# A change to a kernel

A Trainium2 kernel in raw Bass. Each change is traced through the code before it is run; then its result is given, and at the end why.

## The inputs

From the reference program:

~~~python
D_MODEL = 1024
BATCH = 1
SEQ = 256
DEPTH = 1
N_MEM = 256
D_MIX = D_MODEL
N_HEADS_A = 8
N_KV_A = 2
HEAD_DIM_A = 64
GQA_GROUP = N_HEADS_A // N_KV_A
WINDOW = 128
BLOCK = 128
NUM_BUCKETS = 32
MAX_EXACT = NUM_BUCKETS // 2
MAX_DISTANCE = 128
N_HEADS_B = 4
HEAD_DIM_B = 128
CHUNK = 128
CONV_WIDTH = 4
N_HEADS_X = 4
HEAD_DIM_X = D_MODEL // N_HEADS_X
N_GROUPS = 4
EXPERTS_PER_GROUP = 8
N_EXPERTS = N_GROUPS * EXPERTS_PER_GROUP
TOP_K = 2
D_EXPERT = 512
EPS = 1e-6
NEG_INF = -1e30
W_A_Q = N_HEADS_A * HEAD_DIM_A
W_A_KV = N_KV_A * HEAD_DIM_A
W_B = N_HEADS_B * HEAD_DIM_B
IN_WIDTHS = (W_A_Q, W_A_KV, W_A_KV, W_B, W_B, W_B, W_B, N_HEADS_B, N_HEADS_B)
D_IN = sum(IN_WIDTHS)
IN_SPLITS = tuple(int(c) for c in np.cumsum(IN_WIDTHS)[:-1])
kernel_name = 'hymba_swa_mlstm_hmoe_layer'
~~~

The reference program's inputs, by name, type and shape:

~~~text
x: float32 [1, 256, 1024]
mem: float32 [1, 256, 1024]
rel_bias_table: float32 [32, 8]
norm_mix: float32 [1, 1024]
w_in: float32 [1, 1024, 2824]
attn_sinks: float32 [1, 8]
conv_w: float32 [1, 4, 1, 1024]
conv_b: float32 [1, 1024]
gate_bias_i: float32 [1, 4]
gate_bias_f: float32 [1, 4]
mlstm_norm: float32 [1, 512]
w_out: float32 [1, 1024, 1024]
norm_cross: float32 [1, 1024]
norm_mem: float32 [1, 1024]
w_cq: float32 [1, 1024, 1024]
w_ck: float32 [1, 1024, 1024]
w_cv: float32 [1, 1024, 1024]
w_co: float32 [1, 1024, 1024]
norm_moe: float32 [1, 1024]
w_router_group: float32 [1, 1024, 4]
b_router_group: float32 [1, 4]
w_router_expert: float32 [1, 1024, 32]
b_router_expert: float32 [1, 32]
w_exp_gate: float32 [1, 32, 1024, 512]
w_exp_up: float32 [1, 32, 1024, 512]
w_exp_down: float32 [1, 32, 512, 1024]
norm_final: float32 [1024]
~~~

## The kernel

This version passes the check below. Parts that the changes do not touch are left out, as marked.

~~~python
from contextlib import ExitStack
import concourse.bass as bass
from concourse import mybir
F32 = mybir.dt.float32
I32 = mybir.dt.int32
ALU = mybir.AluOpType
ACT = mybir.ActivationFunctionType
AX_X = mybir.AxisListType.X
P = 128
T = 256
NT = T // P
D = 1024
KD = D // P
# ... lines 14 to 24 left out
RING = 6
# ... lines 26 to 28 left out
K_ID, K_TRIU, K_STRICT, K_MTS, K_MST, K_ONES, K_SLOT, K_RG, K_RE = (
    0, 128, 256, 384, 512, 640, 768, 896, 900)
K_ALL = 932
R_MIX, R_CROSS, R_MEM, R_MOE, R_MLSTM, R_CW, R_CB, R_ALL = 0, 8, 16, 24, 32, 36, 68, 76
B_ALL = 8 + 8 + 36
ORDER_OF_JOBS = """
    dve rows xT0a xT0b xT1a xT1b gates    act U0    dve bcum    act U1 bias    dve R0 R1
# ... lines 36 to 44 stand in the diff
        if word in ("dve", "act"):
# ... lines 46 to 56 stand in the diff
        out[name] = (bank, seen.get(bank, 0), last.get(bank))
        seen[bank] = seen.get(bank, 0) + 1
        freed[bank, by] = freed.get((bank, by), 0) + 1
        last[bank] = (by, freed[bank, by])
    return out, last
class Lane:
    def __init__(self, eng, chain):
        self.eng, self.chain, self.count, self.last = eng, chain, {}, None
    def did(self, ins, sem=None):
        sem = self.chain if sem is None else sem
        self.count[sem.name] = self.count.get(sem.name, 0) + 1
        ins.then_inc(sem, 1)
        self.last = (sem, self.count[sem.name])
    def settle(self):
        self.eng.wait_ge(*self.last)
def hymba_layer(nc, x, mem, rel_bias_table, w_in, w_out, w_cq, w_ck, w_cv, w_co, w_exp_gate, w_exp_up,
                w_exp_down, norm_final, vectors, biases, routers, const_tile, const_bands, out):
    jobs, last_of_bank = job_table()
    with ExitStack() as ctx:
        def sb(name, shape, dt=F32):
            return ctx.enter_context(nc.sbuf_tensor(name, shape, dt))
        def sem(name):
            return ctx.enter_context(nc.semaphore(name))
        ring = [sb(f"ring{i}", [P, 8, 512]) for i in range(RING)]
# ... lines 81 to 89 left out
        hT = take(2048).rearrange("p (k t) -> p k t", k=KD)
# ... lines 91 to 93 left out
        hmT = hvo_f[:, 0:2048].rearrange("p (k t) -> p k t", k=KD)
# ... lines 95 to 107 left out
        wg8 = take(64).rearrange("p (k c) -> p k c", k=KD)
        wr = take(8 * 36).rearrange("p (k c) -> p k c", k=KD)
        cst = take(K_ALL)
        vecs = take(R_ALL)
# ... lines 112 to 137 left out
        gbias, sinks, rbias = small[:, 0:8], small[:, 8:16], small[:, 16:52]
# ... lines 139 to 146 left out
        def c3(ap, a):
            return ap.rearrange("p (a b) -> p a b", a=a)
        ident = cst[:, K_ID:K_ID + 128]
        ones = cst[:, K_ONES:K_ONES + 128]
        def over(ap, n):
            return ap.unsqueeze(2).to_broadcast([ap.shape[0], ap.shape[1], n])
        def again(ap, m):
            return ap.unsqueeze(1).to_broadcast([ap.shape[0], m, ap.shape[1]])
        bank = [ctx.enter_context(nc.psum_tensor(f"bank{i}", [P, 512], F32)) for i in range(8)]
        skew = nc.dram_tensor("skew_dram", [HA, P, 384], F32, kind="Internal").ap()
        s_x = [sem(f"s_x{t}") for t in range(NT)]
        s_mem, s_rows, s_cst, s_small = sem("s_mem"), sem("s_rows"), sem("s_cst"), sem("s_small")
# ... lines 159 to 165 stand in the diff
        c_dve, c_act, c_pool, c_pe = sem("c_dve"), sem("c_act"), sem("c_pool"), sem("c_pe")
        s_mean, s_root = sem("s_mean"), sem("s_root")
# ... lines 168 to 179 left out
        s_sig, s_hb = sem("s_sig"), sem("s_hb")
        s_z, s_pe_a, s_pn = sem("s_z"), sem("s_pe_a"), sem("s_pn")
# ... lines 182 to 188 stand in the diff
            eng.wait_ge(s_filled[b], before + 1)
            return bank[b]
        def freed(name, by):
            assert (name, jobs[name][0], by) in JOBS
            return s_freed[jobs[name][0], by]
# ... lines 194 to 199 left out
        N_PL = len(places)
        HVO = 6
        gain_f = hvo_f[:, 0:1024]
        hT_f = hT.rearrange("p k t -> p (k t)")
        xe, gu = hT_f[:, 0:1024].rearrange("p (k s) -> p k s", k=KD), [hT_f[:, 1024:1536], hT_f[:, 1536:2048]]
# ... lines 205 to 217 left out
        lg, gx, gq, ohg, el, eq, oh1, oh2, sel, posr = (
            r3(36), r3(4), r3(4), r3(4), r3(32), r3(32), r3(32), r3(32), r3(32), r3(32))
        gmax, gsum, mr, e1, e2, rr, g1, g2 = (r3(1) for _ in range(8))
# ... lines 221 to 225 left out
        s_we = [[sem(f"s_we{i}_{h}") for h in range(2)] for i in range(N_PL)]
# ... lines 227 to 251 left out
        def load_half(sp, e, which, place, half):
# ... lines 253 to 255 left out
            dst = places[place % N_PL][:, 4 * half:4 * half + 4, :].rearrange("p a b -> p (a b)").rearrange("p (k n) -> p k n", k=k // 2)
            sp.dma_start(dst, src).then_inc(s_we[place % N_PL][half], 16)
        def reached(eng, sem_, n):
            if not isinstance(n, int) or n > 0:
                eng.wait_ge(sem_, n)
        ORDER = ((0, 0), (0, 1), (1, 0), (1, 1), (0, 2), (1, 2))
        LAP = N_PL // 2
        def moe_sync(sp):
            def load(pair, j, n, halves=(0, 1)):
# ... lines 265 to 277 stand in the diff
                    for half in range(2):
                        for jj in (j, j + 1):
                            if half == 0:
                                sem_, count = ((s_gu, 2 * G - 2), (s_down, G - 1), (s_gu, 2 * G - 1))[j // 2]
                                reached(sp, sem_, count)
# ... lines 283 to 285 left out
            with sp.Fori(1, 3) as r:
                for i in range(LAP):
                    one_pair(LAP * r + i + 1, LAP * r + i + 1, i)
            sp.wait_ge(s_cnt, 1)
            with sp.If(sp.value_load(cmaxi[0:1, 0:1], min_val=0, max_val=T) > SLOTS):
                with sp.Fori(1, BLOCKS) as blk:
                    sp.wait_ge(s_down, PAIRS * blk)
                    for j in range(6):
                        load(0, j, j)
                    with sp.Fori(0, 3) as r:
                        for i in range(LAP):
                            one_pair(PAIRS * blk + LAP * r + i + 1, LAP * r + i + 1, i)
                sp.wait_ge(s_down, PAIRS * BLOCKS - 1)
            sp.wait_ge(s_down, PAIRS - 1)
            sp.dma_start(gain_f, norm_final.partition_broadcast(P)).then_inc(s_gain, 16)
            for t in range(NT):
                for half in range(2):
                    cols = slice(half * 512, (half + 1) * 512)
# ... lines 304 to 311 stand in the diff
            did(nc.scalar.activation(rr, rr, ACT.Exp), s_route_e)
            def one_pair(G, blk, r=None, i=None, first=False):
                for e in range(2):
                    n = 2 * G + e + 1
                    act.wait_ge(s_gu, n)
                    act.wait_ge(s_t, n)
                    nc.scalar.copy(gu[e], bank[6][:, :]).then_inc(s_gue, 1)
                    act.wait_ge(s_t, n + 2)
                    g_t = bank[7][:, :].rearrange("p (f s) -> p f s", f=4)[:, :, 0:64]
                    nc.scalar.activation(E_f[e].rearrange("p (f s) -> p f s", f=4), g_t, ACT.Exp, scale=-1.0).then_inc(s_ee, 1)
                reached(act, s_down, G + 1)
                reached(act, s_comb, G)
                nc.scalar.copy(O[:, 0:512], bank[4][:, :])
                nc.scalar.copy(O[:, 512:1024], bank[5][:, :]).then_inc(s_o, 1)
            all_pairs(act, one_pair)
            nc.scalar.copy(mark[:, 0:1], ones[:, 0:1]).then_inc(s_all_o, 1)
            for t in range(NT):
                for half in range(2):
                    act.wait_ge(s_sum, 2 * t + half + 1)
                    cols = slice(half * 512, (half + 1) * 512)
                    did(nc.scalar.activation(xn[:, t, cols], x_sb[:, t, cols], ACT.Square, scale=D ** -0.5,
                                             accum_out=oms[:, 2 * t + half:2 * t + half + 1]), s_sq)
        def moe_pe(pe, open_job, close_job, transposes):
            pe.wait_ge(s_zero, 1)
            def clear_y(t):
                for i in (2 * t, 2 * t + 1):
# ... lines 338 to 358 stand in the diff
            nc.tensor.matmul(b[:, 0:32], strict, sel[:, 0, :], start=True, stop=True)
            nc.tensor.matmul(b[:, 32:64], ones, sel[:, 0, :], start=True, stop=False)
# ... lines 361 to 369 stand in the diff
                n = j if r is None else 6 * (i + 1) + j
                before = (10 if n % N_PL < 6 else 9) * blk
                lap = 0 if r is None else 3 * r
                pe.wait_ge(s_we[n % N_PL][half], 16 * (before + lap + n // N_PL + 1))
                return places[n % N_PL]
            def gather(G):
                reached(pe, s_pg, G + 1)
                for k in range(KD):
                    for t in range(NT):
                        mm = nc.tensor.matmul(bank[4 + k // 4][:, (k % 4) * P:(k % 4 + 1) * P], xn[:, t, k * P:(k + 1) * P],
                                              Pg[:, t, :], start=(t == 0), stop=(t == NT - 1))
                mm.then_inc(s_gat, 1)
            def gate_up(blk, r, i, e):
                for k in range(KD):
                    if k % 4 == 0:
                        w = [expert_half(blk, r, i, 2 * e + m, k // 4) for m in range(2)]
                    for half in range(2):
                        mm = nc.tensor.matmul(bank[6][64 * half:64 * half + 64, :], xe[:, k, 64 * e:64 * e + 64], w[half][:, k, :],
                                              start=(k == 0), stop=(k == KD - 1))
                mm.then_inc(s_gu, 1)
            def turn(G, e):
                reached(pe, s_gue, 2 * G + e + 1)
                reached(pe, s_h, 2 * G + e)
                for f in range(4):
                    mm = nc.tensor.transpose(bank[7][:, f * P:(f + 1) * P], gu[e][:, f * P:(f + 1) * P], ident)
                mm.then_inc(s_t, 1)
            def combine(t, half):
                return nc.tensor.matmul(bank[2 * t + half][:, :], ST[:, t * P:(t + 1) * P], O[:, half * 512:(half + 1) * 512],
# ... lines 398 to 400 left out
            def one_pair(G, blk, r=None, i=None, first=False):
# ... lines 402 to 406 left out
                turn(G, 0)
                gate_up(blk, r, i, 1)
                turn(G, 1)
                reached(pe, s_sg, G + 1)
                for t in range(NT):
                    mm = nc.tensor.transpose(bank[6][:, t * P:(t + 1) * P], Sg[:, t, :], ident)
# ... lines 413 to 422 left out
                for f in range(4):
                    if f % 2 == 0:
                        w = [expert_half(blk, r, i, 4 + e, f // 2)[:, :, :].rearrange("p a b -> p (a b)") for e in range(2)]
                    for half in range(2):
                        for e in range(2):
                            lo = f * 1024 + half * 512
                            mm = nc.tensor.matmul(bank[4 + half][64 * e:64 * e + 64, :], hE[e][:, f * 64:(f + 1) * 64],
# ... lines 430 to 433 left out
            pe.wait_ge(s_all_st, 1)
            for t in range(NT):
# ... lines 436 to 445 stand in the diff
            def wide(ap, n):
                return ap.to_broadcast([P, NT, n])
            def first_of(values, top, ranks, onehot):
                n = values.shape[2]
                tt(onehot, values, wide(top, n), ALU.is_equal)
                tt(onehot, onehot, again(ranks, NT), ALU.mult)
                did(V.tensor_reduce(mr, onehot, AX_X, ALU.max))
# ... lines 453 to 460 stand in the diff
            did(V.tensor_tensor(gx, lg[:, :, 0:4], wide(gmax, 4), ALU.subtract), s_route)
            first_of(lg[:, :, 0:4], gmax, ranks_g, ohg)
            did(V.tensor_scalar(ohg, ohg, 1.0, -NEG, ALU.subtract, ALU.mult))
            settle()
            for t in range(NT):
                did(V.tensor_tensor(c3(el[:, t, :], 4), c3(lg[:, t, 4:36], 4), over(ohg[:, t, :], EG), ALU.add))
# ... lines 467 to 470 left out
            did(V.scalar_tensor_tensor(eq, oh1, 2 * NEG, el, ALU.mult, ALU.add))
# ... lines 472 to 476 left out
            tt(sel, oh1, oh2, ALU.add, s_M)
            b = filled(dve, "pos")
            did(V.tensor_reduce(cmaxf, b[:, 64:96], AX_X, ALU.max))
            did(V.scalar_tensor_tensor(posr, c3(b[:, 0:64], 2), 1.0, sel, ALU.add, ALU.mult), s_pos)
            settle()
            did(V.tensor_scalar(posm[:, :, 0:NE], posr, -1.0, None, ALU.add))
            settle()
            def gates_and_blocks():
                for blk in range(1, BLOCKS + 1):
                    n = NE if blk < BLOCKS else 2
                    did(V.tensor_scalar(posm[:, :, blk * NE:blk * NE + n], posr[:, :, 0:n], -1.0 - blk * SLOTS, None, ALU.add))
                did(V.tensor_copy(cmaxi[:, :], cmaxf), s_cnt)
                dve.wait_ge(s_logit_e, 1)
                did(V.tensor_reduce(gsum, gq, AX_X, ALU.add))
                dve.wait_ge(s_route_e, 1)
                did(V.tensor_scalar(g1, rr, 1.0, None, ALU.add))
# ... lines 493 to 497 left out
                tt(oh1, oh1, wide(g1, 32), ALU.mult)
                tt(oh2, oh2, wide(g2, 32), ALU.mult)
                for blk in range(BLOCKS):
                    did(V.tensor_tensor(comb[:, :, blk * NE:(blk + 1) * NE], oh1, oh2, ALU.add))
                settle()
            slots = cst[:, K_SLOT:K_SLOT + 64]
            def select(G):
                for e in range(2):
                    for t in range(NT):
                        ins = V.tensor_scalar(Pg[:, t, 64 * e:64 * e + 64], slots, posm[:, t, bass.ds(2 * G + e, 1)], None, ALU.is_equal)
                ins.then_inc(s_pg, 1)
            def evacuate_gathered(G):
                reached(dve, s_gat, G + 1)
                for half in range(2):
                    ins = V.tensor_tensor(xe[:, 4 * half:4 * half + 4, :], c3(bank[4 + half][:, :], 4),
                                          over(vecs[:, R_MOE + 4 * half:R_MOE + 4 * half + 4], P), ALU.mult)
                ins.then_inc(s_xe, 1)
# ... lines 515 to 518 left out
            def one_pair(G, blk, r=None, i=None, first=False):
                step = [0]
                def chain(ins):
                    step[0] += 1
                    ins.then_inc(c_moe, 1)
# ... lines 524 to 527 left out
                for e in range(2):
                    for t in range(NT):
                        ins = V.tensor_scalar(Sg[:, t, 64 * e:64 * e + 64], slots, posm[:, t, bass.ds(2 * G + e, 1)],
                                              comb[:, t, bass.ds(2 * G + e, 1)], ALU.is_equal, ALU.mult)
                ins.then_inc(s_sg, 1)
                for e in range(2):
# ... lines 534 to 537 left out
                    turned = bank[7][:, :].rearrange("p (f s) -> p f s", f=4)
                    E4 = E_f[e].rearrange("p (f s) -> p f s", f=4)
                    chain(V.tensor_scalar(E_f[e], E_f[e], 1.0, None, ALU.add))
# ... lines 541 to 546 left out
                V.tensor_copy(ST, bank[6][:, 0:256]).then_inc(s_st, 1)
# ... lines 548 to 550 left out
            for t in range(NT):
                dve.wait_ge(s_y, t + 1)
                for half in range(2):
                    xs = x_sb[:, t, half * 512:(half + 1) * 512]
                    did(V.tensor_tensor(xs, xs, bank[2 * t + half][:, :], ALU.add), s_sum)
            dve.wait_ge(s_gain, 16)
            for t in range(NT):
                dve.wait_ge(s_sq, 2 * t + 2)
                did(V.scalar_tensor_tensor(ms[:, 8 + t:9 + t], oms[:, 2 * t:2 * t + 1], EPS, oms[:, 2 * t + 1:2 * t + 2],
                                           ALU.add, ALU.add), s_mean)
# ... lines 561 to 567 left out
        def _(sp):
            sp.dma_start(x_sb[:, 0, :], x[0, 0:P, :]).then_inc(s_x[0], 16)
            sp.dma_start(cst, const_tile).then_inc(s_cst, 16)
            sp.dma_start(x_sb[:, 1, :], x[0, P:T, :]).then_inc(s_x[1], 16)
            sp.dma_start(rows, vectors).then_inc(s_rows, 16)
            sp.dma_start(wg8, w_cols(w_in, C_G, 8)).then_inc(s_wgates, 16)
            sp.dma_start(small, biases.partition_broadcast(P)).then_inc(s_small, 16)
            front = [w_cols(w_in, C_QB, 512), w_cols(w_in, C_KB, 512), w_cols(w_in, C_QA, 512),
                     w_cols(w_in, C_KA, 256), w_cols(w_in, C_VB, 512), w_cols(w_in, C_OB, 512),
                     w_cols(w_ck, 0, 512), w_cols(w_ck, 512, 512), w_cols(w_cv, 0, 512),
                     w_cols(w_out, 0, 512), w_cols(w_out, 512, 512), w_cols(w_cq, 0, 512), w_cols(w_cq, 512, 512),
                     w_cols(w_cv, 512, 512), w_cols(w_co, 0, 512), w_cols(w_co, 512, 512)]
# ... lines 580 to 586 stand in the diff
                    sp.dma_start(table[0:32, :], rel_bias_table).then_inc(s_table, 16)
                    sp.dma_start(bands, const_bands).then_inc(s_table, 16)
                    sp.dma_start(mem_sb, mem[0].rearrange("(t p) d -> p t d", p=P)).then_inc(s_mem, 16)
                if q == 13:
                    sp.wait_ge(s_left, 1)
                    for half in range(2):
                        load_half(sp, 0, 0, 0, half)
                if q == 3:
                    sp.dma_start(wr, routers.rearrange("(k p) c -> p k c", p=P)).then_inc(s_router, 16)
            moe_sync(sp)
        @block.scalar
        def _(act):
            lane = Lane(act, c_act)
            did, settle = lane.did, lane.settle
            act.wait_ge(s_az, 1)
            did(nc.scalar.activation(az[:, 8:16], az[:, 0:8], ACT.Exp, scale=-1.0))
            settle()
            did(nc.scalar.activation(az[:, 0:8], az[:, 8:16], ACT.Ln, bias=1.0), s_l)
            def unit(n, dst):
                b = filled(act, f"U{n}")
                did(nc.scalar.copy(dst, b[:, :].rearrange("p (a b) -> p a b", a=2) if len(dst.shape) == 3 else b[:, :]),
                    freed(f"U{n}", "act"))
            def unit_done():
                settle()
                did(act.nop(), s_unit)
# ... lines 612 to 615 left out
            bk = filled(act, "bias")
            did(nc.scalar.copy(bias_sb, bk[0:8, 0:384]), freed("bias", "act"))
# ... lines 618 to 621 left out
            did(nc.scalar.activation(silu_e, y_f[:, 0:1024], ACT.Exp, scale=-1.0), s_silu_e)
# ... lines 623 to 632 left out
            did(nc.scalar.activation(em, em, ACT.Exp, scale=-1.0), s_em)
# ... lines 634 to 642 left out
            b6 = filled(act, "U6")
            did(nc.scalar.copy(kaT, b6[:, 0:256]))
            did(nc.scalar.copy(va, b6[:, 256:512].rearrange("p (t d) -> p t d", t=NT)), freed("U6", "act"))
# ... lines 646 to 654 left out
            b = filled(act, "kct")
            act.wait_ge(s_qk, 2)
            did(nc.scalar.copy(kct, b[:, :]), freed("kct", "act"))
            settle()
            did(act.nop(), s_kct)
# ... lines 660 to 663 left out
            def sigmoid_e(n, t):
                b = filled(act, f"U{n}")
                did(nc.scalar.activation(ob[:, t, :], b[:, :], ACT.Exp, scale=-1.0), freed(f"U{n}", "act"))
                settle()
                did(act.nop(), s_sig)
            sigmoid_e(9, 0)
            def pt_copy(name, dst):
                b = filled(act, name)
                did(nc.scalar.copy(dst, b[:, :]), freed(name, "act"))
# ... lines 673 to 675 left out
            did(act.nop(), s_pt)
            sigmoid_e(10, 1)
            def mix_a(t):
                b = filled(act, f"oA{t}")
                did(nc.scalar.copy(hT[:, 0:4, t * P:(t + 1) * P], b[:, :].rearrange("p (c i) -> p c i", c=4)),
                    freed(f"oA{t}", "act"))
                settle()
                did(act.nop(), s_mixA)
# ... lines 684 to 687 left out
            pt_copy("tA1a", PT_f[:, 0:512])
            pt_copy("tA1b", PT_f[:, 512:1024])
            unit(13, ckT[:, 4:6, :])
            pt_copy("tA1c", PT_f[:, 1024:1536])
            pt_copy("tA1d", PT_f[:, 1536:2048])
            settle()
            did(act.nop(), s_pt)
# ... lines 695 to 701 stand in the diff
            for t in range(NT):
                for half in range(2):
                    act.wait_ge(s_cm, 2 * t + half + 1)
                    b = filled(act, f"sX{t}{'ab'[half]}")
                    for g in range(2):
                        h = 2 * half + g
                        ins = nc.scalar.activation(
                            Z_f[:, (t * 4 + h) * 256:(t * 4 + h + 1) * 256], b[:, g * 256:(g + 1) * 256], ACT.Exp,
                            bias=cmax[:, t * 4 + h:t * 4 + h + 1], scale=DX ** -0.5,
                            accum_out=csum[:, t * 4 + h:t * 4 + h + 1])
                        did(ins, freed(f"sX{t}{'ab'[half]}", "act") if g else None)
                settle()
                did(act.nop(), s_cp)
# ... lines 715 to 717 left out
            for i in range(4):
                pt_copy(f"TX{i}", PT_f[:, i * 512:(i + 1) * 512])
                settle()
                did(act.nop(), s_cpt)
            for i in range(4):
                b = filled(act, f"oX{i}")
                did(nc.scalar.copy(hT[:, 2 * i:2 * i + 2, :], b[:, :].rearrange("p (c i) -> p c i", c=2)),
# ... lines 725 to 731 stand in the diff
                b, _, before = jobs[name]
                if before:
                    pe.wait_ge(s_freed[b, before[0]], before[1])
                return bank[b]
            def close_job(name, mm):
                mm.then_inc(s_filled[jobs[name][0]], 1)
            def slot(q):
                pe.wait_ge(s_ring[q % RING], 16 * (q // RING + 1))
                return ring[q % RING]
            def transposes(name, parts, n=128):
                b = open_job(name)
                for i, src in enumerate(parts):
                    mm = nc.tensor.transpose(b[:, i * n:(i + 1) * n], src, ident)
                close_job(name, mm)
            def unit_T(n, q, c0, src):
                w = slot(q)
                b = open_job(f"U{n}")
                for c in range(2):
                    for k in range(KD):
                        mm = nc.tensor.matmul(b[:, c * 256:(c + 1) * 256], w[:, k, c0 + c * 128:c0 + (c + 1) * 128],
                                              src[:, k, :], start=(k == 0), stop=(k == KD - 1))
                close_job(f"U{n}", mm)
                return mm
            def unit_N(n, q, t, src):
                w = slot(q)
                b = open_job(f"U{n}")
                for k in range(KD):
# ... lines 759 to 769 stand in the diff
            close_job("rows", nc.tensor.transpose(b[:, 0:R_ALL], rows, ident[0:R_ALL, 0:R_ALL]))
            for t in range(NT):
                pe.wait_ge(s_xn, t + 1)
                for half in range(2):
                    transposes(f"xT{t}{'ab'[half]}", [xn[:, t, (4 * half + k) * P:(4 * half + k + 1) * P] for k in range(4)])
            pe.wait_ge(s_hT, 4)
            pe.wait_ge(s_wgates, 16)
            b = open_job("gates")
            for t in range(NT):
                for k in range(KD):
                    mm = nc.tensor.matmul(b[:, t * 8:(t + 1) * 8], hT[:, k, t * P:(t + 1) * P], wg8[:, k, :],
                                          start=(k == 0), stop=(k == KD - 1))
            close_job("gates", mm)
            def row_of(name, diag, n):
                pe.wait_ge(s_diag, n)
                b = open_job(name)
                close_job(name, nc.tensor.matmul(b[:, :], ones, diag, start=True, stop=True))
            unit_T(0, 0, 0, hT)
            pe.wait_ge(s_logf, 1)
            b = open_job("bcum")
            for t in range(NT):
                nc.tensor.matmul(b[:, t * 4:(t + 1) * 4], cst[:, K_TRIU:K_TRIU + 128], lf[:, t * 4:(t + 1) * 4],
# ... lines 792 to 798 stand in the diff
            close_job("bias", nc.tensor.matmul(b[0:8, 0:384], table, bands, start=True, stop=True))
            row_of("R0", Dg[0], 1)
            row_of("R1", Dg[1], 2)
# ... lines 802 to 808 stand in the diff
                b = open_job(f"U{n}")
                for c in range(2):
                    for k in range(KD):
                        for half in range(2):
                            h = 4 * half + c0 + c
                            mm = nc.tensor.matmul(b[64 * half:64 * half + 64, c * 256:(c + 1) * 256],
                                                  w[:, k, h * DA:(h + 1) * DA], hT[:, k, :],
                                                  start=(k == 0), stop=(k == KD - 1))
# ... lines 817 to 823 stand in the diff
                nc.tensor.matmul(b[:, 0:256], w[:, k, 0:128], hT[:, k, :], start=(k == 0), stop=(k == KD - 1))
            for t in range(NT):
                for k in range(KD):
# ... lines 827 to 833 stand in the diff
                b = open_job(name)
                for c in range(4):
                    mm = nc.tensor.matmul(b[:, c * 128:(c + 1) * 128], qaT[64 * g:64 * g + 64, c, 0:P],
                                          kaT[64 * g:64 * g + 64, 0:P], start=True, stop=True)
                close_job(name, mm)
            def scores_b(t):
                b = open_job(f"sc{t}")
# ... lines 841 to 843 left out
                close_job(f"sc{t}", mm)
# ... lines 845 to 848 left out
            unit_N(7, 4, 0, hT)
            pe.wait_ge(s_memn, 1)
            for t in range(NT):
# ... lines 852 to 858 stand in the diff
                pe.wait_ge(s_unit, 4)
                if t:
                    pe.wait_ge(s_C, 1)
                    pe.wait_ge(s_q1, 1)
                b = open_job(f"num{t}")
# ... lines 864 to 869 left out
                close_job(f"num{t}", mm)
                b = open_job(f"den{t}")
# ... lines 872 to 876 left out
                close_job(f"den{t}", mm)
            numerator(0)
            def p_transposes(names, per):
                for i, name in enumerate(names):
                    transposes(name, [Z_f[:, (4 * i + j) * P:(4 * i + j + 1) * P] for j in range(4)])
# ... lines 882 to 888 stand in the diff
            for h in range(HB):
                mm = nc.tensor.matmul(b[:, h * P:(h + 1) * P], kct[:, h * P:(h + 1) * P], vb[:, 0, h * P:(h + 1) * P],
                                      start=True, stop=True)
            close_job("Cst", mm)
            b = open_job("nst")
            for h in range(HB):
                mm = nc.tensor.matmul(b[:, h:h + 1], kct[:, h * P:(h + 1) * P], w0[:, h:h + 1], start=True, stop=True)
            close_job("nst", mm)
            def scores_a1(i):
                name = f"sA1{'abcd'[i]}"
                b = open_job(name)
# ... lines 900 to 904 left out
                close_job(name, mm)
            def out_a(t):
                pe.wait_ge(s_pt, t + 1)
                b = open_job(f"oA{t}")
# ... lines 909 to 915 left out
                close_job(f"oA{t}", mm)
# ... lines 917 to 922 left out
            mix_b(0)
            pe.wait_ge(s_hmT, 4)
# ... lines 925 to 931 stand in the diff
            unit_T(13, 7, 0, hmT)
            transposes("tA1c", [Z_f[:, (8 + j) * P:(9 + j) * P] for j in range(4)])
# ... lines 934 to 940 stand in the diff
            pe.wait_ge(s_mixB, 2)
            for i, (q, t) in enumerate(((9, 0), (10, 0), (9, 1), (10, 1))):
                unit_N(19 + i, q, t, hT)
            def c_transposes(t):
                pe.wait_ge(s_x1n, t + 1)
                for half in range(2):
# ... lines 947 to 959 stand in the diff
                    name = f"sX{t}{'ab'[half]}"
                    b = open_job(name)
# ... lines 962 to 964 left out
                            mm = nc.tensor.matmul(b[:, g * 256:(g + 1) * 256], cqT[:, 2 * h + c, t * P:(t + 1) * P],
                                                  ckT[:, 2 * h + c, :], start=(c == 0), stop=(c == 1))
# ... lines 967 to 973 stand in the diff
                    pe.wait_ge(s_cpn, 2)
                transposes(f"TX{i}", [Z_f[:, (t * 4 + 2 * hp + g) * 256 + j * P:(t * 4 + 2 * hp + g) * 256 + (j + 1) * P]
                                      for g in range(2) for t in range(NT)])
            pe.wait_ge(s_unit, 6)
            for h in range(HX):
                pe.wait_ge(s_cpt, 2 * (h // 2) + 2)
                name = f"oX{h}"
                b = open_job(name)
# ... lines 982 to 986 left out
                                              start=(j == 0), stop=(j == NT - 1))
                close_job(name, mm)
# ... lines 989 to 996 stand in the diff
            nc.gpsimd.memset(mhalf, -0.5).then_inc(s_mhalf, 1)
            nc.gpsimd.memset(table, 1.0).then_inc(s_table1, 1)
# ... lines 999 to 1002 left out
            for i, (src, dst, lo, n) in enumerate(roots):
                pool.wait_ge(s_mean, i + 1)
                nc.gpsimd.tensor_tensor(dst[:, lo:lo + n], src[:, lo:lo + n], mhalf[:, 0:n], ALU.pow).then_inc(s_root, 1)
        @block.vector
        def _(dve):
            lane = Lane(dve, c_dve)
            did, settle = lane.did, lane.settle
            V = nc.vector
            def rms_rows(src, dst, lo, roots_before, data_sem, ready):
                for t in range(NT):
                    ready(t)
                    did(V.tensor_tensor_reduce(dst[:, t, :], src[:, t, :], src[:, t, :], 1.0, 0.0, ALU.mult, ALU.add,
                                               ss[:, lo + t:lo + t + 1]))
                    settle()
# ... lines 1017 to 1031 stand in the diff
            settle()
            to_feature_major("xT", hT, R_MIX, s_hT)
            dve.wait_ge(s_small, 16)
            b = filled(dve, "gates")
            did(V.tensor_tensor(c3(gl, 2), c3(b[:, 0:16], 2), again(gbias, 2), ALU.add), freed("gates", "dve"))
            settle()
            did(V.scalar_tensor_tensor(c3(az[:, 0:8], 2), c3(gl, 2)[:, :, 4:8], -1.0, c3(gl, 2)[:, :, 4:8], ALU.mult, ALU.max), s_az)
            dve.wait_ge(s_l, 1)
            did(V.scalar_tensor_tensor(c3(lf, 2), c3(gl, 2)[:, :, 4:8], 0.0, c3(az[:, 0:8], 2), ALU.min, ALU.subtract), s_logf)
            b = filled(dve, "bcum")
            did(V.tensor_copy(b_sb, b[:, 0:8]))
            did(V.tensor_copy(bL, b[:, 8:12]), freed("bcum", "dve"))
            settle()
            did(V.tensor_tensor(c3(a_sb, 2), c3(gl, 2)[:, :, 0:4], c3(b_sb, 2), ALU.subtract))
            settle()
            for t in range(NT):
                did(V.tensor_tensor(c3(Dg[t], 4), again(ident, 4), over(a_sb[:, 4 * t:4 * t + 4], P), ALU.mult), s_diag)
            dve.wait_ge(s_mem, 16)
            for t in range(NT):
                did(V.tensor_tensor_reduce(Z_f[:, 1024:2048], mem_sb[:, t, :], mem_sb[:, t, :], 1.0, 0.0, ALU.mult, ALU.add,
                                           ss[:, 2 + t:3 + t]))
                settle()
            did(V.tensor_scalar(ms[:, 2:4], ss[:, 2:4], 1.0 / D, EPS, ALU.mult, ALU.add), s_mean)
# ... lines 1055 to 1058 left out
            did(dve.nop(), s_memn)
            def conv(c0, n):
                dve.wait_ge(s_unit, n)
                for c in range(c0, c0 + 4):
                    did(V.tensor_scalar(y[:, c, :], u[:, c, 0:256], vecs[:, R_CW + c:R_CW + c + 1],
                                        vecs[:, R_CB + c:R_CB + c + 1], ALU.mult, ALU.add))
                for w in range(1, CONV):
                    settle()
                    for c in range(c0, c0 + 4):
                        did(V.scalar_tensor_tensor(y[:, c, :], u[:, c, w:w + 256],
                                                   vecs[:, R_CW + 8 * w + c:R_CW + 8 * w + c + 1], y[:, c, :],
                                                   ALU.mult, ALU.add))
                settle()
                did(dve.nop(), s_conv)
            def silu(c0, n, scale):
                yy = y_f[:, c0 * 256:(c0 + 4) * 256]
                dve.wait_ge(s_silu_e, n)
                did(V.tensor_scalar(silu_e, silu_e, 1.0, None, ALU.add))
# ... lines 1077 to 1079 left out
                did(V.scalar_tensor_tensor(yy, yy, scale, silu_e, ALU.mult, ALU.mult))
                settle()
                did(dve.nop(), s_qk)
            def row_max(t):
                b = filled(dve, f"R{t}")
# ... lines 1085 to 1162 left out
            def head_out(t, sig_done):
# ... lines 1164 to 1169 left out
                db = filled(dve, f"den{t}")
                dve.wait_ge(s_em, 1)
                h4 = slice(4 * t, 4 * t + 4)
                did(V.tensor_copy(dd[:, h4], db[:, 0:4]), freed(f"den{t}", "dve"))
# ... lines 1174 to 1180 left out
                did(V.tensor_tensor(c3(o, 4), c3(o, 4), over(dd[:, h4], P), ALU.mult))
                settle()
                did(V.tensor_tensor(o, o, nb[:, :], ALU.mult), freed(f"num{t}", "dve"))
# ... lines 1184 to 1186 left out
                did(V.tensor_reduce(hss[:, h4], c3(Dg[0], 4), AX_X, ALU.add))
                settle()
                did(V.tensor_scalar(hms[:, h4], hss[:, h4], 1.0 / DB, EPS, ALU.mult, ALU.add), s_mean)
                dve.wait_ge(s_root, 4 + t)
                did(V.tensor_tensor(c3(o, 4), c3(o, 4), over(hrs[:, h4], P), ALU.mult), s_hb)
            head_out(0, 1)
            b = filled(dve, "Cst")
            did(V.tensor_copy(Cs, b[:, :]), freed("Cst", "dve"))
            b = filled(dve, "nst")
            did(V.tensor_copy(n_sb, b[:, 0:4]), freed("nst", "dve"))
            settle()
            did(dve.nop(), s_C)
            dve.wait_ge(s_filled[jobs["tA0b"][0]], jobs["tA0b"][1] + 1)
# ... lines 1200 to 1204 left out
            def mix_b(t):
                name = f"hb{t}T"
                b = filled(dve, name)
                did(V.tensor_tensor(hT[:, 4:8, t * P:(t + 1) * P], c3(b[:, :], 4), over(vecs[:, R_MLSTM:R_MLSTM + 4], P),
                                    ALU.mult), freed(name, "dve"))
                settle()
                did(dve.nop(), s_mixB)
# ... lines 1212 to 1215 left out
            did(dve.nop(), s_left)
            def residual(n0, t):
                for half in range(2):
                    name = f"U{n0 + 2 * t + half}"
                    b = filled(dve, name)
                    xs = x_sb[:, t, half * 512:(half + 1) * 512]
# ... lines 1222 to 1228 stand in the diff
                    o = slice(t * 4 + 2 * half, t * 4 + 2 * half + 2)
                    did(V.tensor_reduce(cmax[:, o], c3(b[:, :], 2), AX_X, ALU.max))
                    settle()
                    did(V.tensor_scalar(cmax[:, o], cmax[:, o], -DX ** -0.5, None, ALU.mult), s_cm)
            for t in range(NT):
# ... lines 1234 to 1238 left out
                did(V.tensor_tensor(z, z, over(csum[:, o], 256), ALU.mult), s_cpn)
            def residual_co(t):
                residual(27, t)
# ... lines 1242 to 1248 stand in the diff
    import math
    import numpy as np
# ... lines 1251 to 1296 left out
~~~

## The check

Each version is built for the chip and then run in the instruction-level simulator with its race detector on. The run must end, and the outputs must be finite and agree with the reference within bounds. A version can fail by a data race, a semaphore race, a deadlock, NaN or inf, wrong values, a read of memory that it has not written, or a refusal by the build. The simulator fills memory that was never written with NaN and refuses most reads of bytes that still belong to an earlier tile.

## Change 1, to the kernel above

~~~diff
--- before.py
+++ after.py
@@ -36,9 +36,11 @@
     act U2    dve Mb0    act U3    dve Mb1    act U4 U5 U6    dve sA0a sA0b    act kct    dve sc0 sc1
     act U7    dve mT0a mT0b mT1a mT1b    act U8 U9    dve num0 den0    act tA0a tA0b U10
     dve Cst nst sA1a sA1b sA1c sA1d    act oA0    dve hb0T    act U11    dve num1 den1
-    act U12 tA1a tA1b U13 tA1c tA1d    dve hb1T    act U14 oA1 U15    dve U19 U20 U21 U22 cT0a cT0b
-    act U16    dve cT1a cT1b    act U23 U24 U25 U26 sX0a sX0b sX1a sX1b U17 U18 TX0 TX1 TX2 TX3
-    oX0 oX1 oX2 oX3    dve U27 U28 U29 U30 zT0a zT0b zT1a zT1b logit pos"""
+    act U12 tA1a tA1b U13 tA1c tA1d    dve hb1T    act U14 oA1 U15    dve U19 U20 U21 U22    act cT0a cT0b
+    U16    dve cT1a    act cT1b    U23 U24 U25 U26 sX0a sX0b sX1a sX1b U17 U18 TX0 TX1 TX2 TX3
+    oX0 oX1 oX2 oX3    dve U27 U28 U29 U30    act zT0a zT0b    dve logit0 zT1a    act zT1b
+    dve logit1 pos"""
+FIXED_BANK = {"zT0a": 6, "zT0b": 7, "logit0": 4, "zT1a": 6, "zT1b": 7, "logit1": 5, "pos": 6}
 def list_jobs():
     turn, by, out = {True: 0, False: 0}, None, []
     for word in ORDER_OF_JOBS.split():
@@ -46,11 +48,12 @@
             by = word
             continue
         wide = word[0] in "UTx"
-        bank = {"logit": 4, "pos": 5}.get(word, turn[wide] % 4 + (0 if wide else 4))
+        bank = FIXED_BANK.get(word, turn[wide] % 4 + (0 if wide else 4))
         turn[wide] += 1
         out.append((word, bank, by))
     return out
 JOBS = list_jobs()
+LAST_UNIT = ["U1", "U3", "U5", "U6", "U8", "U10", "U12", "U14", "U16", "U21", "U22", "U24", "U26", "U18", "U29", "U30"]
 def job_table():
     seen, freed, last, out = {}, {}, {}, {}
     for name, bank, by in JOBS:
@@ -159,7 +162,6 @@
         s_table = sem("s_table")
         s_wgates, s_router = sem("s_wgates"), sem("s_router")
         s_ring = [sem(f"s_ring{i}") for i in range(RING)]
-        s_slot_used = sem("s_slot_used")
         s_filled = [sem(f"s_filled{i}") for i in range(8)]
         s_freed = {(i, e): sem(f"s_freed{i}_{e}") for i in range(8) for e in ("dve", "act")}
         s_skew, s_T = sem("s_skew"), sem("s_T")
@@ -182,7 +184,7 @@
         s_pt, s_mixA, s_mixB = sem("s_pt"), sem("s_mixA"), sem("s_mixB")
         s_hc, s_cm, s_cp, s_cpn, s_cpt, s_co = (
             sem("s_hc"), sem("s_cm"), sem("s_cp"), sem("s_cpn"), sem("s_cpt"), sem("s_co"))
-        s_x1n, s_x2n, s_hz = sem("s_x1n"), sem("s_x2n"), sem("s_hz")
+        s_x1n, s_x2n, s_hz, s_hc_act, s_hz_act = sem("s_x1n"), sem("s_x2n"), sem("s_hz"), sem("s_hc_act"), sem("s_hz_act")
         s_out = sem("s_out")
         def filled(eng, name):
             b, before, _ = jobs[name]
@@ -265,13 +267,14 @@
                 e, which = ORDER[j]
                 for half in halves:
                     load_half(sp, 2 * pair + e, which, n, half)
-            for n, sem_, count in ((1, s_slot_used, 11), (2, s_slot_used, 12), (3, s_slot_used, 13),
-                                   (5, s_slot_used, 14),
-                                   (4, s_slot_used, 14),
-                                   (6, s_slot_used, 14),
-                                   (7, s_co, 1),
-                                   (8, s_slot_used, 15), (9, s_slot_used, 16)):
-                sp.wait_ge(sem_, count)
+            for n, q in ((1, 10), (2, 11), (3, 12), (5, 13),
+                         (4, 13),
+                         (6, 13),
+                         (7, None), (8, 14), (9, 15)):
+                if q is None:
+                    sp.wait_ge(s_co, 1)
+                else:
+                    filled(sp, LAST_UNIT[q])
                 load(n // 6, n % 6, n)
             def one_pair(G, pair, i, first_j=0):
                 for j in range(first_j, 6, 2):
@@ -304,8 +307,10 @@
                     sp.wait_ge(s_outn, 2 * t + half + 1)
                     sp.dma_start(out[0, t * P:(t + 1) * P, cols], xn[:, t, cols]).then_inc(s_out, 16)
             sp.wait_ge(s_out, 64)
-        def moe_act(act, lane):
+        def moe_act(act, lane, evacuate):
             did, settle = lane.did, lane.settle
+            for name in ("zT0a", "zT0b", "zT1b"):
+                evacuate(name, hT, R_MOE, s_hz_act)
             act.wait_ge(s_route, 1)
             did(nc.scalar.activation(gq, gx, ACT.Exp), s_logit_e)
             act.wait_ge(s_route, 2)
@@ -338,21 +343,19 @@
                     before = last_of_bank[i]
                     pe.wait_ge(s_freed[i, before[0]], before[1])
                     nc.tensor.matmul(bank[i][:, :], zeros[:, 0:P], zeros, start=True, stop=True)
+            pe.wait_ge(s_router, 16)
             for t in range(NT):
                 pe.wait_ge(s_x2n, t + 1)
                 for half in range(2):
                     transposes(f"zT{t}{'ab'[half]}", [xn[:, t, (4 * half + k) * P:(4 * half + k + 1) * P] for k in range(4)])
-                if t == 0:
-                    clear_y(0)
-            pe.wait_ge(s_hz, 4)
-            pe.wait_ge(s_router, 16)
-            b = open_job("logit")
-            for t in range(NT):
+                pe.wait_ge(s_hz_act, (2, 3)[t])
+                if t:
+                    pe.wait_ge(s_hz, 1)
+                b = open_job(f"logit{t}")
                 for k in range(KD):
-                    mm = nc.tensor.matmul(b[:, t * 36:(t + 1) * 36], hT[:, k, t * P:(t + 1) * P], wr[:, k, :],
-                                          start=(k == 0), stop=(k == KD - 1))
-            close_job("logit", mm)
-            clear_y(1)
+                    mm = nc.tensor.matmul(b[:, 0:36], hT[:, k, t * P:(t + 1) * P], wr[:, k, :], start=(k == 0), stop=(k == KD - 1))
+                close_job(f"logit{t}", mm)
+            clear_y(0)
             pe.wait_ge(s_M, 1)
             b = open_job("pos")
             strict = cst[:, K_STRICT:K_STRICT + 128]
@@ -361,9 +364,8 @@
             nc.tensor.matmul(b[:, 32:64], strict, sel[:, 1, :], start=False, stop=True)
             nc.tensor.matmul(b[:, 64:96], ones, sel[:, 0, :], start=True, stop=False)
             close_job("pos", nc.tensor.matmul(b[:, 64:96], ones, sel[:, 1, :], start=False, stop=True))
-            for i in (6, 7):
-                before = last_of_bank[i]
-                pe.wait_ge(s_freed[i, before[0]], before[1])
+            clear_y(1)
+            pe.wait_ge(s_freed[7, last_of_bank[7][0]], last_of_bank[7][1])
             for i in range(2):
                 pe.nop().then_inc(s_t, 1)
             def expert_half(blk, r, i, j, half):
@@ -436,10 +438,10 @@
                 for half in range(2):
                     mm = combine(t, half)
                 mm.then_inc(s_y, 1)
-        def moe_dve(dve, lane, rms_rows, to_feature_major):
+        def moe_dve(dve, lane, rms_rows, evacuate):
             did, settle = lane.did, lane.settle
             V = nc.vector
-            to_feature_major("zT", hT, R_MOE, s_hz)
+            evacuate("zT1a", hT, R_MOE, s_hz)
             def tt(o, a, b, op, sem_=None):
                 did(V.tensor_tensor(o, a, b, op), sem_)
                 settle()
@@ -453,8 +455,9 @@
                 settle()
                 tt(onehot, onehot, wide(mr, n), ALU.is_equal)
             ranks_g, ranks_e = cst[:, K_RG:K_RG + 4], cst[:, K_RE:K_RE + 32]
-            b = filled(dve, "logit")
-            did(V.tensor_tensor(lg, c3(b[:, 0:72], 2), again(rbias, NT), ALU.add), freed("logit", "dve"))
+            for t in range(NT):
+                b = filled(dve, f"logit{t}")
+                did(V.tensor_tensor(lg[:, t, :], b[:, 0:36], rbias, ALU.add), freed(f"logit{t}", "dve"))
             settle()
             did(V.tensor_reduce(gmax, lg[:, :, 0:4], AX_X, ALU.max))
             settle()
@@ -580,7 +583,7 @@
             assert len(front) == FRONT
             for q, src in enumerate(front):
                 if q >= RING:
-                    sp.wait_ge(s_slot_used, q - RING + 1)
+                    filled(sp, LAST_UNIT[q - RING])
                 sp.dma_start(ring[q % RING][:, :, 0:src.shape[2]], src).then_inc(s_ring[q % RING], 16)
                 if q == 0:
                     sp.wait_ge(s_table1, 1)
@@ -695,7 +698,19 @@
             unit(14, ckT[:, 6:8, :])
             mix_a(1)
             unit(15, cv[:, 0, 0:512])
+            def evacuate(name, dst, r, data_sem):
+                t, half = int(name[2]), "ab".index(name[3])
+                b = filled(act, name)
+                for k in range(4):
+                    ins = nc.scalar.activation(dst[:, 4 * half + k, t * P:(t + 1) * P], b[:, k * P:(k + 1) * P], ACT.Copy,
+                                               scale=vecs[:, r + 4 * half + k:r + 4 * half + k + 1])
+                    did(ins, freed(name, "act") if k == 3 else None)
+                settle()
+                did(act.nop(), data_sem)
+            evacuate("cT0a", hT, R_CROSS, s_hc_act)
+            evacuate("cT0b", hT, R_CROSS, s_hc_act)
             unit(16, cv[:, 1, 0:512])
+            evacuate("cT1b", hT, R_CROSS, s_hc_act)
             for i in range(4):
                 unit(23 + i, cqT[:, 2 * i:2 * i + 2, :])
             unit_done()
@@ -725,7 +740,7 @@
                     freed(f"oX{i}", "act"))
             settle()
             did(act.nop(), s_co)
-            moe_act(act, lane)
+            moe_act(act, lane, evacuate)
         @block.tensor
         def _(pe):
             def open_job(name):
@@ -759,11 +774,6 @@
                     mm = nc.tensor.matmul(b[:, :], src[:, k, t * P:(t + 1) * P], w[:, k, :],
                                           start=(k == 0), stop=(k == KD - 1))
                 close_job(f"U{n}", mm)
-            def used_after(name, slots=1):
-                b, before, _ = jobs[name]
-                pe.wait_ge(s_filled[b], before + 1)
-                for _ in range(slots):
-                    pe.nop().then_inc(s_slot_used, 1)
             pe.wait_ge(s_cst, 16)
             pe.wait_ge(s_rows, 16)
             b = open_job("rows")
@@ -792,7 +802,6 @@
                                  start=True, stop=True)
             close_job("bcum", nc.tensor.matmul(b[:, 8:12], ones, lf[:, 0:4], start=True, stop=True))
             unit_T(1, 0, 256, hT)
-            used_after("U1")
             pe.wait_ge(s_table1, 1)
             pe.wait_ge(s_table, 32)
             b = open_job("bias")
@@ -802,7 +811,6 @@
             unit_T(2, 1, 0, hT)
             row_of("Mb0", Dg[0], 3)
             unit_T(3, 1, 256, hT)
-            used_after("U3")
             row_of("Mb1", Dg[1], 4)
             def unit_qa(n, c0):
                 w = slot(2)
@@ -817,7 +825,6 @@
                 close_job(f"U{n}", mm)
             unit_qa(4, 0)
             unit_qa(5, 2)
-            used_after("U5")
             w = slot(3)
             b = open_job("U6")
             for k in range(KD):
@@ -827,7 +834,6 @@
                     mm = nc.tensor.matmul(b[:, 256 + t * P:256 + (t + 1) * P], hT[:, k, t * P:(t + 1) * P],
                                           w[:, k, 128:256], start=(k == 0), stop=(k == KD - 1))
             close_job("U6", mm)
-            used_after("U6")
             pe.wait_ge(s_unit, 3)
             for g in range(2):
                 name = f"sA0{'ab'[g]}"
@@ -852,7 +858,6 @@
                 for half in range(2):
                     transposes(f"mT{t}{'ab'[half]}", [mem_sb[:, t, (4 * half + k) * P:(4 * half + k + 1) * P] for k in range(4)])
             unit_N(8, 4, 1, hT)
-            used_after("U8")
             unit_N(9, 5, 0, hT)
             def numerator(t):
                 pe.wait_ge(s_P, t + 1)
@@ -882,7 +887,6 @@
             pe.wait_ge(s_pn, 1)
             p_transposes(["tA0a", "tA0b"], 4)
             unit_N(10, 5, 1, hT)
-            used_after("U10")
             pe.wait_ge(s_vw, 1)
             pe.wait_ge(s_kct, 1)
             b = open_job("Cst")
@@ -925,7 +929,6 @@
             unit_T(11, 6, 0, hmT)
             numerator(1)
             unit_T(12, 6, 256, hmT)
-            used_after("U12")
             pe.wait_ge(s_pn, 2)
             transposes("tA1a", [Z_f[:, j * P:(j + 1) * P] for j in range(4)])
             transposes("tA1b", [Z_f[:, (4 + j) * P:(5 + j) * P] for j in range(4)])
@@ -934,7 +937,6 @@
             transposes("tA1d", [Z_f[:, (12 + j) * P:(13 + j) * P] for j in range(4)])
             mix_b(1)
             unit_T(14, 7, 256, hmT)
-            used_after("U14")
             out_a(1)
             unit_N(15, 8, 0, hmT)
             pe.wait_ge(s_mixA, 2)
@@ -947,13 +949,11 @@
                     transposes(f"cT{t}{'ab'[half]}", [xn[:, t, (4 * half + k) * P:(4 * half + k + 1) * P] for k in range(4)])
             c_transposes(0)
             unit_N(16, 8, 1, hmT)
-            used_after("U16", 3)
             c_transposes(1)
-            pe.wait_ge(s_hc, 4)
+            pe.wait_ge(s_hc, 1)
+            pe.wait_ge(s_hc_act, 3)
             for i, (q, c) in enumerate(((11, 0), (11, 256), (12, 0), (12, 256))):
                 unit_T(23 + i, q, c, hT)
-                if c:
-                    used_after(f"U{23 + i}")
             pe.wait_ge(s_unit, 5)
             for t in range(NT):
                 for half in range(2):
@@ -967,7 +967,6 @@
                     close_job(name, mm)
             unit_N(17, 13, 0, hmT)
             unit_N(18, 13, 1, hmT)
-            used_after("U18")
             for i in range(4):
                 j, hp = i % 2, i // 2
                 if i == 0:
@@ -989,8 +988,6 @@
             pe.wait_ge(s_co, 1)
             for i, (q, t) in enumerate(((14, 0), (15, 0), (14, 1), (15, 1))):
                 unit_N(27 + i, q, t, hT)
-                if t:
-                    used_after(f"U{27 + i}")
             moe_pe(pe, open_job, close_job, transposes)
         @block.gpsimd
         def _(pool):
@@ -1017,15 +1014,17 @@
                     did(V.tensor_scalar(ms[:, lo + t:lo + t + 1], ss[:, lo + t:lo + t + 1], 1.0 / D, EPS, ALU.mult, ALU.add), s_mean)
                     dve.wait_ge(s_root, roots_before + t + 1)
                     did(V.tensor_scalar(dst[:, t, :], src[:, t, :], rs[:, lo + t:lo + t + 1], None, ALU.mult), data_sem)
+            def evacuate(name, dst, r, data_sem):
+                t, half = int(name[2]), "ab".index(name[3])
+                b = filled(dve, name)
+                did(V.tensor_tensor(dst[:, 4 * half:4 * half + 4, t * P:(t + 1) * P], c3(b[:, :], 4),
+                                    over(vecs[:, r + 4 * half:r + 4 * half + 4], P), ALU.mult), freed(name, "dve"))
+                settle()
+                did(dve.nop(), data_sem)
             def to_feature_major(names, dst, r, data_sem):
                 for t in range(NT):
-                    for half in range(2):
-                        name = names + f"{t}{'ab'[half]}"
-                        b = filled(dve, name)
-                        did(V.tensor_tensor(dst[:, 4 * half:4 * half + 4, t * P:(t + 1) * P], c3(b[:, :], 4),
-                                            over(vecs[:, r + 4 * half:r + 4 * half + 4], P), ALU.mult), freed(name, "dve"))
-                        settle()
-                        did(dve.nop(), data_sem)
+                    for half in "ab":
+                        evacuate(f"{names}{t}{half}", dst, r, data_sem)
             rms_rows(x_sb, xn, 0, 0, s_xn, lambda t: dve.wait_ge(s_x[t], 16))
             b = filled(dve, "rows")
             did(V.tensor_copy(vecs, b[:, 0:R_ALL]), freed("rows", "dve"))
@@ -1222,7 +1221,7 @@
                     did(V.tensor_tensor(xs, xs, b[:, :], ALU.add), freed(name, "dve"))
                 settle()
             rms_rows(x_sb, xn, 4, 5, s_x1n, lambda t: residual(19, t))
-            to_feature_major("cT", hT, R_CROSS, s_hc)
+            evacuate("cT1a", hT, R_CROSS, s_hc)
             for t in range(NT):
                 for half in range(2):
                     b = filled(dve, f"sX{t}{'ab'[half]}")
@@ -1242,7 +1241,7 @@
                 if t == 0:
                     did(V.memset(zeros, 0.0), s_zero)
             rms_rows(x_sb, xn, 6, 7, s_x2n, residual_co)
-            moe_dve(dve, lane, rms_rows, to_feature_major)
+            moe_dve(dve, lane, rms_rows, evacuate)
 _INS = ["x", "mem", "rel_bias_table", "w_in", "w_out", "w_cq", "w_ck", "w_cv", "w_co",
         "w_exp_gate", "w_exp_up", "w_exp_down", "norm_final"]
 def constants():
~~~

### Trace

1. The diff, in order.
 - Job string and `FIXED_BANK`: cT0a, cT0b, cT1b, zT0a, zT0b, zT1b move to act; logit splits into logit0/logit1 (banks 4, 5); zT uses banks 6, 7; pos goes to 6.
 - `LAST_UNIT` is added, and `s_slot_used` and `used_after` are removed. SP waits through `filled` instead.
 - New semaphores: `s_hc_act`, `s_hz_act`.
 - `moe_act` evacuates three zT jobs. `moe_pe` reorders the logits and both `clear_y` calls, and the closing wait covers bank 7 only.
 - `moe_dve` evacuates zT1a and adds `rbias` per t.
 - The scalar block gains `evacuate` and three cT calls; PE waits `s_hc` 1 and `s_hc_act` 3; the DVE gets a factored `evacuate`.

2. Banks. Counting narrow words from rows=0: hb1T=35, oA1=36 (bank 4), cT0a=37 (5), cT0b=38 (6), cT1a=39 (7), cT1b=40 (4), sX0a..sX1b=41..44 (5,6,7,4), oX0..oX3=45..48 (5,6,7,4). Fixed banks follow: zT0a 6 after oX1, zT0b 7 after oX2, logit0 4 after oX3, zT1a 6 after zT0a, zT1b 7 after zT0b, logit1 5 after oX0, pos 6 after zT1a. PE issues zT0a, zT0b, logit0, zT1a, zT1b, logit1, pos, which is the list order, so every `before` count is the right one.

3. Owners. `freed` asserts `(name, bank, by)`. Act frees cT0a, cT0b, cT1b, zT0a, zT0b, zT1b; the DVE frees cT1a, zT1a, logit0, logit1. The string names the same owners. Each job increments its `s_freed` once: act does so at k=3, the DVE on its single instruction. Within each bank the engines consume in list order.

4. Ring reuse. q0: U0,U1; q1: U2,U3; q2: U4,U5; q3: U6; q4: U7,U8; q5: U9,U10; q6: U11,U12; q7: U13,U14; q8: U15,U16; q9: U19,U21; q10: U20,U22; q11: U23,U24; q12: U25,U26; q13: U17,U18; q14: U27,U29; q15: U28,U30. The last of each gives U1 U3 U5 U6 U8 U10 U12 U14 U16 U21 U22 U24 U26 U18 U29 U30: all sixteen entries agree. First trip: q=6 waits for U1. Middle: q=13 waits for U14. Last: q=15 waits for U21. The removed block counted slots 8, 9 and 10 together after U16; SP has already waited for U16 at q=14, so nothing is lost there. Expert places: old counts 11, 12, 13, 14 become q 10, 11, 12, 13; 15 and 16 become q 14 and 15. Places 4 and 6 had count 14 (U18), and q=13 is U18. The signal now comes from the closing matmul, whose increment the Trainium skill's PSUM page treats as a completion signal, and matmuls complete in program order.

5. Could several increments meet an SP wait on `s_filled`? Only `close_job` on PE increments it, in order, and the printed MoE code has no job inside its loops. The counts are monotone.

6. Cross evacuation. Does act overwrite hT while U21 or U22 still reads it? PE issues U19..U22, then the cT0a transposes; act waits on cT0a filled, which follows those matmuls. Earlier hT writers: `mix_a` and `mix_b` settle and signal `s_mixA`/`s_mixB`, which PE waits for before U19. U23 reads all of hT after `s_hc` 1 (cT1a) and `s_hc_act` 3 (cT0a, cT0b, cT1b), so four quarters are covered. `evacuate` settles on the k=3 instruction before the nop; ScalarE's queue is strict FIFO, and the printed sX loop settles on its second half the same way.

7. Does dropping cT1b from the DVE let it overwrite xn row 1 too soon? Its next xn writes are in `rms_rows(..., residual_co)`, after filled U27, issued on PE well after the cT1b transposes. The order holds.

8. New operand: `nc.scalar.activation(dst, b, ACT.Copy, scale=vecs[:, c:c+1])`. ScalarE reads PSUM and writes SBUF, in fp32; the activation page allows a [128,1] pointer scale. Input [128,128], output [128,128]. vecs was written by the DVE from rows long before, and reaches act through PE waits on later DVE signals. The multiplication is the one `tensor_tensor` did.

9. MoE evacuation. zT0a is filled after U27..U30 on PE, so hT is free of readers. logit0 waits `s_hz_act` 2, covering columns 0..127. logit1 waits 3 plus `s_hz` 1, covering the rest. Could this wait in a circle? Act leaves oX, signals `s_co`, then waits for zT0a, which needs `s_x2n` 1 from DVE and the bank from act itself, already freed. The DVE waits for U27..U30, then zT1a, then logit0. PE needs no DVE action between zT1 and logit1 except zT1a. No cycle.

10. `lg[:, t, :]` gets `b[:, 0:36]` plus `rbias` (small 16:52, 36 wide): shapes agree, one PSUM input. `lg` is complete for both t before `settle`.

11. Bank 6 after pos. The DVE's pos reads increment `c_dve` and `s_pos`, never `s_freed`, so a wait on `last_of_bank[6]` would hang; the diff waits only on 7. Does `gate_up` then overwrite pos early? `gather` waits `s_pg` 1, which `select` raises after `posr` and `posm` are settled, and `gate_up` needs xe, which the DVE writes after gather. Bank 6 is safe. Banks 4 and 5, read by the DVE as logits, are covered by the same `s_pg`. Bank 7's act read is covered by the freed wait.

12. `clear_y`. Banks 0..3 were last freed by DVE through U27..U30, and the waits remain inside it. Now clear_y(0) follows logit1 and clear_y(1) follows pos, so `zeros` is read while the DVE routes. Where `zeros` lies is among left-out lines; no printed line has the DVE write it again, so no overlap is shown. The bank clears still precede every `combine` on PE.

13. Weighing. No printed line gives a fault. The riskiest access is the first `gate_up` into bank 6 where pos lived, closed by `reached(pe, s_pg, G + 1)`. The remaining doubt is the unseen placement of `zeros`. The forecast is that the version runs, with matching values.

Verdict before the run: it passes the check (chance of passing: 84 in 100).

### Result

The version passed the check.

## Why change 1 passed

A near version deadlocked:

~~~text
DeadlockException: Deadlock detected!
simulate(): machine quiescent with 28 timeline(s) still parked — deadlock:
  core 0 I-120: parked on SemWait { wait: SyncWait { sync_type: semaphore, id: 232, ant_name: Some("s_gu"), wait_mode: sem_ge_imm, wait_value: Some(1), wait_reg: None }, receive_overhead_ns: 0 }
  core 0 I-1928: parked on SemWait { wait: SyncWait { sync_type: semaphore, id: 131, ant_name: Some("s_freed4_dve"), wait_mode: sem_ge_imm, wait_value: Some(8), wait_reg: None }, receive_overhead_ns: 29 }
[cut]
~~~

From that version to this one:

~~~diff
--- before.py
+++ after.py
@@ -41,4 +41,5 @@
     oX0 oX1 oX2 oX3    dve U27 U28 U29 U30    act zT0a zT0b    dve logit0 zT1a    act zT1b
     dve logit1 pos"""
+FIXED_BANK = {"zT0a": 6, "zT0b": 7, "logit0": 4, "zT1a": 6, "zT1b": 7, "logit1": 5, "pos": 6}
 def list_jobs():
     turn, by, out = {True: 0, False: 0}, None, []
@@ -48,5 +49,5 @@
             continue
         wide = word[0] in "UTx"
-        bank = {"logit0": 4, "logit1": 5, "pos": 6}.get(word, turn[wide] % 4 + (0 if wide else 4))
+        bank = FIXED_BANK.get(word, turn[wide] % 4 + (0 if wide else 4))
         turn[wide] += 1
         out.append((word, bank, by))
~~~

The easiest place to break is an inversion. PE issues logit0 before zT1a, but the DVE runs `evacuate("zT1a", hT, R_MOE, s_hz)` first and reads `logit0` later. This is safe only if zT1a's bank does not wait for logit0 to be freed. `FIXED_BANK` ensures that: zT1a is in bank 6, whose previous job zT0a is freed by act, while logit0 is alone in bank 4 after oX3.

In the near version the rotation placed zT1a. It is narrow word 52, so it fell in bank 4, directly after logit0. `open_job` then waits on logit0's DVE free. The DVE frees of bank 4 are rows, R0, sA0a, sc1, mT1b, sA1b, hb0T, then logit0: the eighth. That is the parked `s_freed4_dve` at `wait_value: Some(8)`, so I-1928 is very likely PE opening zT1a. The DVE waits for zT1a to be filled and cannot free logit0, so the two wait on each other. I-120 on `s_gu`, likely SP's MoE prefetch, is downstream.

The deciding rule comes from the code: `open_job` waits for the previous job's free in that bank. The message supplies the count. The chip is not run.

The trace in hindsight. The forecast was right. Steps 2 and 9 decide it together: step 2 puts "zT1a 6 after zT0a", and step 9 gives the DVE order "then zT1a, then logit0" with no cycle. The inversion against PE's order was listed but never singled out, and step 13 called the bank 6 reuse by `gate_up` the riskiest access. The recount of narrow words (oA1 36, oX3 48), of the sixteen `LAST_UNIT` entries and of the old slot counts agrees. Step 12 rested on the left-out place of `zeros`; the pass shows no fault there in this simulator run. The left-out start of PE's `one_pair` also underlies step 11.

To carry over. When bank jobs are reassigned, check for each job whether the engine that must free its bank's previous job first waits for the new job itself, especially where that engine consumes jobs in another order than PE issues them.
